# A change to a kernel

A Trainium2 kernel in Tile. Each change is traced through the code before it is run; then its result is given, and at the end why.

## The inputs

From the reference program:

~~~python
D_MODEL = 1024
BATCH = 1
SEQ = 1024
DEPTH = 1
MEM_LEN = 256
EPS = 1e-6
GLA_HEADS = 4
GLA_DK = 64
GLA_DV = 128
GLA_RANK = 16
GLA_TAU = 16.0
GLA_CHUNK = 64
SWA_HEADS = 8
SWA_KV_HEADS = 2
SWA_DH = 64
WINDOW = 128
REL_BUCKETS = 32
REL_MAX_DIST = 128
CROSS_HEADS = 4
CROSS_DH = D_MODEL // CROSS_HEADS
D_FF = 2816
CONV_WIDTH = 3
GLA_KW = GLA_HEADS * GLA_DK
GLA_VW = GLA_HEADS * GLA_DV
SWA_QW = SWA_HEADS * SWA_DH
SWA_KVW = SWA_KV_HEADS * SWA_DH
D_MIX = GLA_VW + SWA_QW
IN_SPLITS = (GLA_KW, GLA_KW, GLA_VW, GLA_VW, GLA_RANK, SWA_QW, SWA_KVW, SWA_KVW)
D_IN = 2320
kernel_name = "hybrid_gla_swa_parallel_heads"
_drawn_inputs = setup_inputs
def setup_inputs(seed: int = 0) -> dict:
    key = jax.random.key(seed)
    ks = jax.random.split(key, 24)
    f32 = jnp.float32
    def nrm(k, shape, scale):
        return jax.random.normal(k, shape, f32) * scale
    def gain(k, shape):
        return 1.0 + 0.02 * jax.random.normal(k, shape, f32)
    return {
        "x": nrm(ks[0], (BATCH, SEQ, D_MODEL), 1.0),
        "mem": nrm(ks[1], (BATCH, MEM_LEN, D_MODEL), 1.0),
        "norm_mix": gain(ks[2], (DEPTH, D_MODEL)),
        "w_in": nrm(ks[3], (DEPTH, D_MODEL, D_IN), D_MODEL ** -0.5),
        "w_alpha": nrm(ks[4], (DEPTH, GLA_RANK, GLA_KW), GLA_RANK ** -0.5),
        "b_alpha": nrm(ks[5], (DEPTH, GLA_KW), 0.1),
        "gla_gain": gain(ks[6], (DEPTH, GLA_DV)),
        "rel_bias": nrm(ks[7], (REL_BUCKETS, SWA_HEADS), 0.5),
        "sinks": nrm(ks[8], (DEPTH, SWA_HEADS), 0.5),
        "w_out": nrm(ks[9], (DEPTH, D_MIX, D_MODEL), D_MIX ** -0.5),
        "norm_cross": gain(ks[10], (DEPTH, D_MODEL)),
        "norm_mem": gain(ks[11], (DEPTH, D_MODEL)),
        "w_q_c": nrm(ks[12], (DEPTH, D_MODEL, D_MODEL), D_MODEL ** -0.5),
        "w_k_c": nrm(ks[13], (DEPTH, D_MODEL, D_MODEL), D_MODEL ** -0.5),
        "w_v_c": nrm(ks[14], (DEPTH, D_MODEL, D_MODEL), D_MODEL ** -0.5),
        "w_o_c": nrm(ks[15], (DEPTH, D_MODEL, D_MODEL), D_MODEL ** -0.5),
        "norm_ffn": gain(ks[16], (DEPTH, D_MODEL)),
        "w_up": nrm(ks[17], (DEPTH, D_MODEL, 2 * D_FF), D_MODEL ** -0.5),
        "conv_w": nrm(ks[18], (DEPTH, CONV_WIDTH, 2 * D_FF), CONV_WIDTH ** -0.5),
        "conv_b": nrm(ks[19], (DEPTH, 2 * D_FF), 0.01),
        "w_down": nrm(ks[20], (DEPTH, D_FF, D_MODEL), D_FF ** -0.5),
        "norm_final": gain(ks[21], (D_MODEL,)),
    }
def setup_inputs(seed=0):
    import zlib
    import numpy as np
    out = dict(_drawn_inputs(seed))
    spreads = {}
    factors = {'norm_mix': 3.032,
     'b_alpha': 2.792,
     'gla_gain': 6.208,
     'sinks': 28.939,
     'norm_cross': 8.0,
     'norm_mem': 8.0,
     'norm_ffn': 12.017,
     'conv_b': 24.029,
     'norm_final': 7.523}
    for name, (base, spread) in spreads.items():
        noise = np.random.default_rng([zlib.crc32(name.encode()), seed]).standard_normal(out[name].shape)
        drawn = base * np.exp(spread * noise) if base else spread * noise
        out[name] = __import__('jax').numpy.asarray(drawn.astype(out[name].dtype))
    for name, factor in factors.items():
        out[name] = (out[name] * factor).astype(out[name].dtype)
    return out
~~~

## The kernel

This version passes the check below. Parts that the changes do not touch are left out, as marked.

~~~python
# ... lines 1 to 3 stand in the diff
import concourse.bass as bass
import concourse.tile as tile
from concourse import mybir
from concourse.masks import make_identity
F32 = mybir.dt.float32
F32R = mybir.dt.float32r
BF16 = mybir.dt.bfloat16
I32 = mybir.dt.int32
AF = mybir.ActivationFunctionType
ALU = mybir.AluOpType
PSUM = bass.MemoryType.PSUM
DRAM = bass.MemoryType.DRAM
P = 128
T = 1024
D = 1024
NT = T // P
NK = D // P
MEM = 256
DFF = 2816
NJ = DFF // P
EPS = 1e-6
BUCKETS = 32
NREL = 383
NW = 6
NPLAIN = 3
# ... lines 29 to 31 left out
def rel_onehot():
    m = np.zeros((BUCKETS + 1, NREL), np.float32)
    for i in range(NREL):
# ... lines 35 to 37 left out
        elif n < 16:
# ... lines 39 to 43 left out
class Layer:
    def __init__(self, ctx, tc, a, out):
        self.tc, self.nc, self.a, self.out = tc, tc.nc, a, out
        e = ctx.enter_context
        self.const = e(tc.tile_pool(name="const", bufs=1))
        self.tiny = e(tc.tile_pool(name="tiny", bufs=3))
        self.dram = e(tc.tile_pool(name="dram", bufs=1, space=DRAM))
# ... lines 51 to 55 left out
    def pool(self, name, side="left"):
        with self.tc.tile_pool(name=name, bufs=1, side=side, reuse_waits="tile") as p:
            yield lambda tag, shape=(P, T), dt=F32, bufs=1: p.tile(list(shape), dt, name=self.name(tag), tag=tag,
                                                                  bufs=bufs)
    def wslot(self, s, shape=(P, NK, P)):
        return self.wnew("w", shape, F32R, NW)
    def stage(self, shape=(P, NK, P)):
        return self.wnew("st", shape, F32, 3)
    def small(self, s, shape, dt=F32, bufs=3):
        return self.tiny.tile(list(shape), dt, name=self.name(s), tag=s, bufs=bufs)
    def bc_tile(self, s):
        return self.const.tile([P, T], F32, name=self.name(s), tag="bc", bufs=1)
    @contextmanager
    def banks(self, **roles):
# ... lines 70 to 72 left out
    def bank(self, role):
        return self.psum.tile([P, 512], F32, name=self.name("ps" + role), tag=role, bufs=self.roles[role])
    def split(self, src, hi, lo, gain=None):
        nc = self.nc
        if gain is None:
            h = nc.scalar.copy(out=hi, in_=src)
            l = nc.vector.tensor_tensor(out=lo, in0=src, in1=hi.bitcast(F32), op=ALU.subtract)
        else:
            h = nc.scalar.mul(out=hi, in_=src, mul=gain)
            l = nc.vector.scalar_tensor_tensor(out=lo, in0=src, scalar=gain, in1=hi.bitcast(F32),
                                               op0=ALU.mult, op1=ALU.subtract)
        return h, l
    def load(self, pieces, shape=(P, NK, P), alloc=None, parts=1, gains=None):
        st = self.fetch(pieces, shape)
# ... lines 87 to 90 left out
        hi, lo = alloc("wh", shape), alloc("wl", shape)
# ... lines 92 to 95 left out
    def fetch(self, pieces, shape=(P, NK, P)):
        st = self.stage(shape)
        for dst, src in pieces:
# ... lines 99 to 103 left out
    def load_cols(self, w, c0, gains=None):
        return self.load(self.columns(w, c0), gains=gains)
    def mm3(self, out, lh, ll, rh, rl, start, stop):
        mm = self.nc.tensor.matmul
        mm(out, lhsT=lh, rhs=rh, start=start, stop=False)
        mm(out, lhsT=lh, rhs=rl, start=False, stop=False)
        mm(out, lhsT=ll, rhs=rh, start=False, stop=stop)
    def proj_t(self, w, act, evac, order=range(NK), role="F"):
        hi, lo = w
        order = list(order)
        for h in range(2):
            ps = self.bank(role)
            for k in order:
                xh, xl = act(k, h)
                self.mm3(ps, hi[:, k], lo[:, k], xh, xl, k == order[0], k == order[-1])
            evac(slice(512 * h, 512 * h + 512), ps)
    @staticmethod
    def whole(tiles):
        return lambda k, h: tuple(t[:, 512 * h:512 * h + 512] for t in tiles[k])
    def rsqrt(self, dst, ssq, n, width):
        nc = self.nc
        for f in self.rsqrt_steps(dst, ssq, n, width):
            f()
    def rsqrt_steps(self, dst, ssq, n, width):
        nc = self.nc
        v = self.small("rs_v", [P, 8])[:, :width]
        t = self.small("rs_t", [P, 8])[:, :width]
        y = self.small("rs_y", [P, 8])[:, :width]
        def guess():
            nc.vector.tensor_scalar(out=v, in0=ssq, scalar1=1.0 / n, scalar2=EPS, op0=ALU.mult, op1=ALU.add)
            nc.scalar.activation(out=t, in_=v, func=AF.Ln)
            nc.scalar.activation(out=y, in_=t, func=AF.Exp, scale=-0.5)
        def newton():
            nc.vector.tensor_tensor(out=t, in0=y, in1=y, op=ALU.mult)
            nc.vector.tensor_tensor(out=t, in0=t, in1=v, op=ALU.mult)
            nc.vector.tensor_scalar(out=t, in0=t, scalar1=-0.5, scalar2=1.5, op0=ALU.mult, op1=ALU.add)
            nc.vector.tensor_tensor(out=dst, in0=y, in1=t, op=ALU.mult)
        return guess, newton
    def sumsq(self, src, acc, n):
        junk = self.const.tile([P, T], BF16, name=self.name("junk"), tag="junk", bufs=1)
        self.nc.scalar.activation(out=junk[:, :n], in_=src, func=AF.Square, accum_out=acc)
    def broadcast_rows(self, cols, bc, halves=(0, 1), role="O"):
        nc = self.nc
        for h in halves:
            ps = self.bank(role)
            for i in range(4):
# ... lines 150 to 155 stand in the diff
        for i in range(NT):
            nc.tensor.matmul(ps[:, i:i + 1], lhsT=sq[:, i * P:(i + 1) * P], rhs=self.ones[:, 0:1],
                             start=True, stop=True)
        r = self.small("rstd", [P, NT])
        self.rsqrt(r, ps[:, :NT], D, NT)
        return r
    def act_set(self, s, after):
        with self.tc.issue_after(after.ins):
            self.nc.scalar.preload_act_table_set(s)
    def constants(self):
        nc, a, const = self.nc, self.a, self.const
        nc.scalar.preload_act_table_set(EXP_LN)
        self.ident = const.tile([P, P], F32, name="ident")
        make_identity(nc, self.ident)
        self.ones = const.tile([P, P], F32, name="ones")
        nc.vector.memset(self.ones, 1.0)
        rows = [("norm_mix", a["norm_mix"], 8), ("norm_mem", a["norm_mem"], 8), ("norm_cross", a["norm_cross"], 8),
                ("norm_ffn", a["norm_ffn"], 8), ("gla_gain", a["gla_gain"], 1), ("conv_b", a["conv_b"], 44),
                ("cw0", a["conv_w"][:, 0], 44), ("cw1", a["conv_w"][:, 1], 44), ("cw2", a["conv_w"][:, 2], 44)]
        self.vec = const.tile([P, 2 * P], F32, name="vec")
        self.col = {}
        self.vec_rows = rows
        self.vec_at = 0
    def vectors(self, group, new, queue):
        nc, base = self.nc, self.vec_at
        v = new("vrows", [P, P], bufs=2)
        at = 0
        for nm, src, n in group:
            queue.dma_start(out=v[at:at + n, :], in_=src.rearrange("o (n p) -> (o n) p", p=P))
            self.col[nm] = base + at
            at += n
        ps = self.bank("O")
        nc.tensor.transpose(ps[:, :at], v[:at, :], self.ident[:at, :at])
        nc.vector.tensor_copy(out=self.vec[:, base:base + at], in_=ps[:, :at])
        self.vec_at += at
# ... lines 191 to 202 left out
    def v(self, nm, i=0):
        c = self.col[nm] + i
        return self.vec[:, c:c + 1]
    def swa_bias(self, new):
# ... lines 207 to 212 left out
        ps = self.bank("O")
# ... lines 214 to 216 left out
        line = self.dram.tile([8, NREL], F32, name="line")
# ... lines 218 to 223 left out
        src = skew[:, 127:127 + P * (NREL - 1)].rearrange("h (q i) -> q h i", i=NREL - 1)
# ... lines 225 to 229 left out
        ps = self.bank("O")
# ... lines 231 to 238 left out
    def memory_rows(self):
        nc, a = self.nc, self.a
        rows = []
# ... lines 242 to 253 left out
    def memory_transposed(self, rows, new):
        nc = self.nc
        parts = [[new("wg", [P, 3, MEM], F32R, 8) for _ in range(2)] for _ in range(3)]
# ... lines 257 to 267 left out
    def memory_parts(self, new):
# ... lines 269 to 273 left out
        weights, banks, keys = {}, [], []
        def room():
            return new("la", [P, 2, 512], F32R, 2)
# ... lines 277 to 285 left out
        def prepare(n):
            if n < 8:
                c, k = 2 * (n // 4), 2 * (n % 4)
                shape, pieces = (P, 2, 512), [(lambda t: t, wv[:, k:k + 2, 256 * c:256 * c + 512])]
            else:
                shape, pieces = (P, NK, P), self.columns(a["w_k_c"][0], (n - 8) * P)
# ... lines 292 to 332 left out
        for k, (hi, lo) in enumerate(self.x):
# ... lines 334 to 353 left out
    def row_tile(self, i, weights, evac, role="F"):
        n, hs, ls = weights
        ps = self.bank(role)
# ... lines 357 to 365 left out
        def evac(i, ps):
            r = self.rstd[:, i:i + 1]
            nc.scalar.mul(out=self.ga[:, i], in_=ps[:, 0:16], mul=r)
            for d, c in ((self.sv, 16), (self.gva, 144)):
                nc.vector.tensor_scalar(out=d[:, i], in0=ps[:, c:c + P], scalar1=r, scalar2=None, op0=ALU.mult)
# ... lines 371 to 386 left out
        st = [load_weights(0, 3), load_weights(3, 6)]
# ... lines 388 to 391 left out
        self.rstd = self.const.tile([P, NT], F32, name="rstd_x")
# ... lines 393 to 411 left out
        with self.tc.manual_schedule(engines={e.PE, e.DVE, e.Activation}):
# ... lines 413 to 440 left out
        def evac(i, ps):
            self.nc.vector.tensor_scalar(out=self.gvb[i // 2][:, i % 2], in0=ps[:, :n],
                                         scalar1=self.rstd[:, i:i + 1], scalar2=None, op0=ALU.mult)
        ps = [self.bank(r) for r in "FFS"]
# ... lines 445 to 462 left out
        for _ in self.cols_parts(t, w, scale):
# ... lines 464 to 466 left out
        hi, lo = w
# ... lines 468 to 479 left out
        for tiles, tag, c0, n, scale in ((self.gk, "gk", 256, 2, 1.0), (self.gq, "gq", 0, 2, 0.125),
                                         (self.gr, "gr", 1024, 4, 1.0)):
# ... lines 482 to 488 left out
        self.sq = []
# ... lines 490 to 502 left out
        nc.scalar.copy(out=wal, in_=wf)
# ... lines 504 to 510 left out
        at = new("prob", [96, T], F32R, 4)
        halves = [slice(0, 512), slice(512, 1024)]
# ... lines 513 to 556 left out
        nc.scalar.copy(out=self.ke[:, g].rearrange("p i c -> p (i c)"), in_=pk)
# ... lines 558 to 566 left out
        parts = self.cols_gla(keep)
# ... lines 568 to 592 left out
        def parts(*which):
            for n in which:
                out[n] = multiply(n)
# ... lines 596 to 604 left out
        with self.tc.manual_schedule(engines={mybir.EngineType.DVE, mybir.EngineType.Activation}):
# ... lines 606 to 678 left out
        ps = [self.bank("S").rearrange("p (q t v) -> p q t v", q=2, t=2) for _ in range(2)]
# ... lines 680 to 687 left out
    def gla_states(self, i, state, ps, new, between=None):
# ... lines 689 to 717 left out
        mm = self.nc.tensor.matmul
# ... lines 719 to 733 left out
    def gla_norm(self, po, new, after=None):
# ... lines 735 to 768 left out
        sl = slice((i % 4) * P, (i % 4 + 2) * P)
# ... lines 770 to 772 left out
    def swa(self, new, fill):
        nc = self.nc
        self.ow_d = self.dram.tile([2, 2, 2, P, T], F32, name="ow_d")
        with self.tc.manual_schedule(engines={mybir.EngineType.PE}):
            probs, last = self.swa_softmax(0, new)
            for b in range(NT):
                done = probs
                if b < NT - 1:
                    probs, last = self.swa_softmax(b + 1, new)
# ... lines 782 to 790 left out
    def swa_softmax(self, b, new):
# ... lines 792 to 795 left out
        ps = [[self.bank("S").rearrange("p (t k) -> p t k", t=2) for _ in range(2)] for _ in range(2)]
# ... lines 797 to 803 left out
        for u in range(2):
# ... lines 805 to 813 left out
            us = slice(4 * u, 4 * u + 4)
# ... lines 815 to 817 left out
            for n in range(4):
                last = nc.scalar.activation(out=prob[:, n, :nk], in_=prob[:, n, :nk], func=AF.Exp,
# ... lines 820 to 822 left out
            last = nc.scalar.activation(out=es, in_=es, func=AF.Exp)
# ... lines 824 to 843 left out
    def swa_values(self, b, pts, new):
# ... lines 845 to 854 left out
        for s, t in enumerate(ow):
            for u in range(2):
                dst = self.ow_d[s, u, b // 4].rearrange("p (t q) -> p t q", t=2)[:, :, (b % 4) * P:(b % 4 + 1) * P]
                src = t[:, 256 * u:256 * u + 256].bitcast(F32).rearrange("p (t q) -> p t q", t=2)
                nc.gpsimd.dma_start(out=dst, in_=src)
    def swa_mix(self):
        for h in range(2):
            for u in range(2):
                hi, lo = (self.xnew("x", [P, 2, 512], F32R, 16) for _ in range(2))
# ... lines 864 to 868 left out
    def mix_out(self, new, hcnew):
        nc, a = self.nc, self.a
        w = a["w_out"][0]
        self.h1_d = self.dram.tile([NK, P, T], F32, name="h1_d")
        self.hc = []
        ss = self.bc_tile("ss")
        for j in range(NK):
            c = slice(j * P, (j + 1) * P)
            pieces = [(lambda t: t[:, 0:4], w[0:512, c].rearrange("(kt p) c -> p kt c", p=P))]
            for g in range(2):
                pieces.append((lambda t, g=g: t[64 * g:64 * g + 64, 4:8],
                               w[512 + 256 * g:768 + 256 * g, c].rearrange("(kt p) c -> p kt c", p=64)))
            if j % 2 == 0:
                self.hc.append(self.act_pair(hcnew))
            def evac(sl, ps, j=j):
                res = new("res", [P, 512], bufs=3)
                nc.gpsimd.dma_start(out=res, in_=self.xt_d[j, :, sl])
                hi, lo = self.hc[j // 2][sl.start // 512]
                self.add_residual(ps, res, ss[:, sl], j == 0, hi[:, j % 2], lo[:, j % 2], self.v("norm_cross", j), new)
                nc.gpsimd.dma_start(out=self.h1_d[j, :, sl], in_=res)
            with self.tc.issue_after(self.turned.ins), self.tc.issue_after(self.scaled.ins):
                self.proj_t(self.load(pieces), lambda k, h: self.mix[k, h], evac, order=(4, 5, 6, 7, 0, 1, 2, 3))
        self.ss_cross = ss
    @staticmethod
    def act_pair(new):
        return [Layer.act_part(new, h) for h in range(2)]
    @staticmethod
    def act_part(new, h):
        return tuple(new(f"act{h}", [P, 2, 512], F32R, 8) for _ in range(2))
    @staticmethod
    def paired(acts):
        return lambda k, h: tuple(t[:, k % 2] for t in acts[k // 2][h])
    def add_residual(self, ps, res, ss, first, hi, lo, gain, new):
        nc = self.nc
        nc.vector.tensor_tensor(out=res, in0=ps, in1=res, op=ALU.add)
        if hi is not None:
            self.split(res, hi, lo, gain)
        if first:
            nc.scalar.activation(out=ss, in_=res, func=AF.Square)
        else:
# ... lines 909 to 915 stand in the diff
        self.oc = []
        act = self.paired(self.hc)
        for h in range(4):
            q = [(new("q", dt=F32R, bufs=8), new("q", dt=F32R, bufs=8)) for _ in range(2)]
            kt = new("kv", [P, 2, 2, MEM], F32R, 4)
            vm = new("kv", [P, 2, 2, MEM], F32R, 4)
            nc.sync.dma_start(out=kt.bitcast(F32).rearrange("p s d m -> p (s d m)"), in_=self.k_d[h])
            nc.sync.dma_start(out=vm.bitcast(F32).rearrange("p s d m -> p (s d m)"), in_=self.v_d[h])
            for d in range(2):
                def evac(sl, ps, d=d):
                    self.split(ps, q[d][0][:, sl], q[d][1][:, sl])
                self.proj_t(self.load_cols(a["w_q_c"][0], (2 * h + d) * P), act, evac)
                if h == d == 0:
                    rc = self.rstd_of_sum(self.ss_cross)
# ... lines 930 to 937 stand in the diff
                        tk = slice((2 * g + i) * P, (2 * g + i + 1) * P)
                        for d in range(2):
                            self.mm3(ps[:, i], q[d][0][:, tk], q[d][1][:, tk], kt[:, 0, d], kt[:, 1, d],
                                     d == 0, d == 1)
                    mx = self.small("cmx", [P, 2])
                    nc.vector.tensor_reduce(out=mx, in_=ps, axis=mybir.AxisListType.X, op=ALU.max)
                    nc.vector.tensor_tensor(out=mx, in0=mx, in1=nrs[:, 2 * g:2 * g + 2], op=ALU.mult)
                    pr = cpnew("cp", [P, 2, MEM], bufs=3)
                    den = self.small("cden", [P, 2])
                    for i in range(2):
                        nc.scalar.activation(out=pr[:, i], in_=ps[:, i], func=AF.Exp, bias=mx[:, i:i + 1],
                                             scale=rs[:, 2 * g + i:2 * g + i + 1], accum_out=den[:, i:i + 1])
                    nc.vector.reciprocal(out=den, in_=den)
                    for i in range(2):
                        nc.vector.tensor_scalar(out=pr[:, i], in0=pr[:, i], scalar1=den[:, i:i + 1], scalar2=None,
                                                op0=ALU.mult)
                    pt = self.bank("T").rearrange("p (k q) -> p k q", k=2)
                    for k in range(2):
# ... lines 956 to 1015 stand in the diff
        self.s = [[] for _ in range(4)]
        for q in range(4):
            x0, x1 = self.h2[q], self.h2[4 + q]
            tt(out=x1[:, t1], in0=x0[:, t1], in1=x1[:, t1], op=ALU.add)
            tt(out=x0[:, t1], in0=x0[:, t0], in1=x0[:, t1], op=ALU.subtract)
            tt(out=x0[:, t0], in0=x1[:, t1], in1=x0[:, t0], op=ALU.subtract)
            tt(out=x1[:, t0], in0=x1[:, t0], in1=x0[:, t0], op=ALU.subtract)
            for n, t in enumerate((x1[:, t1], x0[:, t0], x0[:, t1], x1[:, t0])):
                self.s[n].append(t)
    def ffn_split_sums(self, hcnew, which):
        for n, half in which:
            parts = [self.act_part(hcnew, half) for _ in range(2)]
            dst = [(t[0][:, q], t[1][:, q]) for t in parts for q in range(2)]
            for src, (hi, lo) in zip(self.s[n - 1], dst):
                self.split(src, hi, lo)
            self.s[n - 1] = dst
# ... lines 1032 to 1068 stand in the diff
        b11, b21, b22, t1, t2, t3, t4 = weights
        s1, s2, s3, s4 = self.s
        def product(ps, b, a, first):
            for q in range(4):
                for n, (l, r) in enumerate(((0, 0), (0, 1), (1, 0))):
                    nc.tensor.matmul(ps, lhsT=b[l][:, q], rhs=a[q][r], start=first and q == 0 and n == 0,
                                     stop=first and q == 3 and n == 2, skip_group_check=not first)
        ug, uv = new("uy", bufs=4), new("uy", bufs=4)
        v1, u2, u3 = (xnew("c", [P, 512], bufs=4) for _ in range(3))
        p1, p6, p5 = (self.bank("FS"[j % 2]) for _ in range(3))
        t0, t1s = slice(0, 512), slice(512, 1024)
        product(p1, b11, self.ab[0, 0], True)
        nc.scalar.copy(out=v1, in_=p1)
        product(p6, t2, s2, True)
        tt(out=u2, in0=p6, in1=v1, op=ALU.add)
        product(p1, b21, self.ab[0, 1], False)
        nc.scalar.copy(out=ug[:, t0], in_=p1)
        product(p6, t3, s3, False)
        tt(out=u3, in0=p6, in1=v1, op=ALU.add)
        product(p5, t1, s1, True)
        tt(out=uv[:, t1s], in0=p5, in1=u3, op=ALU.add)
        product(p1, t4, self.ab[1, 1], True)
        tt(out=ug[:, t1s], in0=p1, in1=u3, op=ALU.add)
        product(p5, b22, s4, False)
        tt(out=uv[:, t0], in0=p5, in1=u2, op=ALU.add)
        return ug, uv
    def conv(self, u, j, new):
# ... lines 1096 to 1098 left out
        for s, nm in ((1, "cw1"), (2, "cw0")):
            nc.vector.scalar_tensor_tensor(out=y[:, s:], in0=u[:, :T - s], scalar=self.v(nm, j), in1=y[:, s:],
                                           op0=ALU.mult, op1=ALU.add)
        return y
    def ffn_up(self, j, us, new):
        nc = self.nc
        yg = self.conv(us[0], j, new)
        yv = self.conv(us[1], NJ + j, new)
        last = nc.scalar.activation(out=yg, in_=yg, func=AF.Silu)
        nc.vector.tensor_tensor(out=yg, in0=yg, in1=yv, op=ALU.mult)
        nc.gpsimd.dma_start(out=self.g_d[j], in_=yg)
        return last
    def down_loads(self, pre, hcnew):
        nc, n = self.nc, NJ // 2
        slots = iter([lambda: pre("pre", [P, 2, 512], F32, 6)] * 6 + [lambda: hcnew("act0", [P, 2, 512], F32, 8)] * 8 +
                     [lambda: hcnew("act1", [P, 2, 512], F32, 8)] * 8 +
                     [lambda: self.dnew("res", [P, 2, 512], F32, 17)] * 17)
        a = {(h, kh): [None] * n for h in range(2) for kh in range(2)}
        b = {(kh, c): [None] * n for kh in range(2) for c in range(2)}
        def fetch(x, key, k, tile, count):
            x[key][k:k + count] = [tile[:, q] for q in range(count)]
            if x is a:
                src = self.g_d[n * key[1] + k:n * key[1] + k + count, :, 512 * key[0]:512 * key[0] + 512]
                src = src.rearrange("k p t -> p k t")
            else:
                src = self.a["w_down"][0, (n * key[0] + k) * P:(n * key[0] + k + count) * P,
# ... lines 1125 to 1139 left out
    def ffn_down(self, pre, hcnew):
        nc, n = self.nc, NJ // 2
        tt = nc.vector.tensor_tensor
        sub, add, mult = ALU.subtract, ALU.add, ALU.mult
        a, b, blocks, ends, stream = self.down_loads(pre, hcnew)
        a11, a12, a21, a22 = a[0, 0], a[0, 1], a[1, 0], a[1, 1]
        b11, b12, b21, b22 = b[0, 0], b[0, 1], b[1, 0], b[1, 1]
# ... lines 1147 to 1152 left out
        def operand(src, new=None):
# ... lines 1154 to 1159 left out
        def product(ps, left, right, first, before=(), later=(), ops=(), tail=1, end=None):
            lows = {}
            def step(i, k, g, w):
                tk = slice(i * P, (i + 1) * P)
                for m, (l, r) in enumerate(((0, 0), (0, 1), (1, 0))):
                    nc.tensor.matmul(ps[i], lhsT=g[:, l, tk], rhs=w[:, r], start=first and k == 0 and m == 0,
                                     stop=first and k == n - 1 and m == 2, skip_group_check=not first)
            ops, later = list(ops), list(later)
            srcs = [None] * len(ops)
            def more(k):
                while len(srcs) <= min(k + 1, n - 1):
                    srcs.append((left(len(srcs)), right(len(srcs))))
                if len(ops) <= k < n:
                    new = pre if tail > 3 and k == n - 1 else None
                    ops.append(tuple(operand(t, new) for t in srcs[k]))
                    lows[k] = self.low
            more(0)
            for f in before:
                f()
            more(AHEAD - 1)
            for k in range(n):
                if k < n - tail:
                    for i in range(4):
                        step(i, k, *ops[k])
                elif k == n - tail:
                    for q in range(k, n):
                        more(q)
                    if end:
                        for f in later:
                            f()
                        end(lambda i: [step(i, q, *ops[q]) for q in range(n - tail, n)])
                        break
                    for i in range(4):
                        for q in range(k, n):
                            step(i, q, *ops[q])
                more(k + AHEAD)
                cut = len(later) // (n - k) if k < n - 1 else len(later)
                for f in later[:cut]:
                    f()
                later = later[cut:]
            return lows
# ... lines 1201 to 1229 left out
        def finish(t, r, done, dc, todo, tc, queue=nc.gpsimd):
# ... lines 1231 to 1233 left out
            def two():
                sl = slice(512 * tc, 512 * tc + 512)
# ... lines 1236 to 1273 left out
        def s1(k):
# ... lines 1275 to 1279 left out
        late = [half_row(c12[i], c11[i], i, 0) for i in range(4)]
        y = [self.bank(r) for r in "FSFS"]
        product(y, s1, lambda k: b11[k], True, done)
        def t2(k):
# ... lines 1284 to 1290 left out
        before = [snapshot(x[i], c22[i], 4 + i, 1) for i in range(4)]
# ... lines 1292 to 1298 left out
        def s4(k):
# ... lines 1300 to 1306 left out
        def end(bank):
            with self.tc.manual_schedule(engines={mybir.EngineType.PE, mybir.EngineType.DVE,
# ... lines 1309 to 1311 left out
                rows = [finish(i, factors[i][0], c11[i], 0, c12[i], 1, nc.scalar if i == 3 else nc.gpsimd)
                        for i in range(4)]
                for i in range(4):
# ... lines 1315 to 1320 left out
                    rows[i][0]()
                rows[3][1]()
        product(y, s4, lambda k: b22[k], False, [half_row(x[i], c21[i], 4 + i, 0) for i in range(4)], later, tail=4,
                end=end)
    def run(self):
        self.mix = {}
        wstack, psums = ExitStack(), ExitStack()
        self.wnew = wstack.enter_context(self.pool("wpool", "right"))
        xs = ExitStack()
        with xs:
            self.xnew = xs.enter_context(self.pool("xpool", "right"))
            with self.pool("keep") as keep:
                psums.enter_context(self.banks(F=2, S=4, O=2))
# ... lines 1334 to 1341 left out
                    self.gla_gates(keep, new)
                    self.cols_swa(new)
                    self.save_x(new)
                    self.gate_silu(self.swa(new, self.swa_fill(keep)))
                    first = self.row_weights([(640, 384)], range(4))
                with self.pool("p2") as new, self.tc.manual_schedule(engines={mybir.EngineType.PE}):
                    n, hs, ls = self.row_weights([(640, 384)], range(4, NK), lambda s, sh: new("wg", sh, F32R, 8))
                    rows = self.memory_rows()
                    self.rows_b(new, (n, first[1] + hs, first[2] + ls), self.memory_transposed(rows, new))
                    prepare, multiply = self.memory_parts(new)
                    xs.close()
                    self.xnew = xs.enter_context(self.pool("mix", "right"))
                    self.gla(new, prepare, multiply)
            hcs, o8s = ExitStack(), ExitStack()
            hcs.enter_context(self.pool("shift"))("shift", [P, 304])
            hcnew = hcs.enter_context(self.pool("hc"))
            o8 = o8s.enter_context(self.pool("o8"))
            with self.pool("p3") as new:
                self.mix_out(new, hcnew)
# ... lines 1361 to 1379 stand in the diff
                            self.ffn_sums()
                        silu = self.ffn_up(j - 1, us, new)
                        us = self.up_plain(weights, new)
                    self.ffn_split_sums(hcnew, ((2, 0), (1, 0)))
                    weights = self.up_weights(NPLAIN, wnew)
                    self.ffn_split_sums(hcnew, ((3, 1), (4, 1)))
                    silu = self.ffn_up(NPLAIN - 1, us, new)
                pre = pres.enter_context(self.pool("pre"))
                with self.pool("xy") as xnew:
                    for j in range(NPLAIN, NJ):
                        if j > NPLAIN:
                            weights = self.up_weights(j, wnew)
                        us = self.up_winograd(j, weights, new, xnew)
                        if j == NJ - 1:
                            down = self.ffn_down(pre, hcnew)
                            next(down)
                        silu = self.ffn_up(j, us, new)
            self.act_set(EXP_LN, silu)
            with wstack, hcs, pres, self.pool("res") as self.dnew:
                list(down)
_INS = ["x", "mem", "norm_mix", "w_in", "w_alpha", "b_alpha", "gla_gain", "rel_bias", "sinks", "w_out",
        "norm_cross", "norm_mem", "w_q_c", "w_k_c", "w_v_c", "w_o_c", "norm_ffn", "w_up", "conv_w", "conv_b",
        "w_down", "norm_final"]
def build(shapes):
    import concourse.bacc as bacc
    nc = bacc.Bacc("TRN2", target_bir_lowering=False, num_devices=1, dynamic_dma_scratch_size=1024)
    a = {n: nc.dram_tensor(f"in_{n}_dram", s, F32, kind="ExternalInput").ap() for n, s in shapes.items()}
    out = nc.dram_tensor("out_0_dram", (1, T, D), F32, kind="ExternalOutput").ap()
    with tile.TileContext(nc) as tc, ExitStack() as ctx:
        Layer(ctx, tc, a, out).run()
    return nc
def kernel(**inputs):
    from concourse.bass_utils import run_bass_kernel_spmd
    arrays = {n: np.ascontiguousarray(inputs[n]) for n in _INS}
    arrays["onehot"] = rel_onehot()
    nc = build({n: v.shape for n, v in arrays.items()})
    r = run_bass_kernel_spmd(nc, [{f"in_{n}_dram": v for n, v in arrays.items()}], core_ids=[0])
    return r.results[0]["out_0_dram"]
~~~

## The check

Each version is built for the chip and then run in the instruction-level simulator with its race detector on. The run must end, and the outputs must be finite and agree with the reference within bounds. A version can fail by a data race, a semaphore race, a deadlock, NaN or inf, wrong values, a read of memory that it has not written, or a refusal by the build. The simulator fills memory that was never written with NaN and refuses most reads of bytes that still belong to an earlier tile. Tile gives a tile its slot at its first write; tiles of one tag take their slots in the order in which the code first writes them, while other ready work may be reordered; a deadlock over slots is found when the kernel is built.

## Change 1, to the kernel above

~~~diff
--- before.py
+++ after.py
@@ -1,3 +1,4 @@
+import itertools
 import math
 from contextlib import ExitStack, contextmanager
 import numpy as np
@@ -150,6 +151,13 @@
                 nc.tensor.matmul(ps[:, i * P:(i + 1) * P], rhs=self.ident, start=True, stop=True,
                                  lhsT=cols[:, 4 * h + i:4 * h + i + 1].to_broadcast([P, P]))
             nc.scalar.copy(out=bc[:, 512 * h:512 * h + 512], in_=ps)
+    def rstd_half(self, r, sq, half):
+        ps = self.bank("O")
+        for i in range(4 * half, 4 * half + 4):
+            self.nc.tensor.matmul(ps[:, i:i + 1], lhsT=sq[:, i * P:(i + 1) * P], rhs=self.ones[:, 0:1],
+                                  start=True, stop=True)
+        sl = slice(4 * half, 4 * half + 4)
+        self.rsqrt(r[:, sl], ps[:, sl], D, 4)
     def rstd_of_sum(self, sq):
         nc = self.nc
         ps = self.bank("O")
@@ -909,7 +917,63 @@
             sq = new("sq", [P, 512], bufs=2)
             nc.scalar.activation(out=sq, in_=res, func=AF.Square)
             nc.vector.tensor_tensor(out=ss, in0=ss, in1=sq, op=ALU.add)
-    def cross(self, new, cpnew, o8):
+    def out_operands(self, new, hcnew):
+        tt = self.nc.vector.tensor_tensor
+        t0, t1 = slice(0, 512), slice(512, 1024)
+        x0, x1 = self.oc[:4], self.oc[4:]
+        self.wo = {n: [None] * 4 for n in ("a11", "a12", "a22", "s1", "s2", "s3", "s4")}
+        def pair(n, q):
+            if n in ("a11", "a12"):
+                return tuple(hcnew("act0", [P, 2, 512], F32R, 8) for _ in range(2))
+            if n in ("a22", "s3"):
+                return tuple(hcnew("act1", [P, 2, 512], F32R, 8) for _ in range(2))
+            tag, bufs = ("kv", 4) if n == "s4" else ("q", 8)
+            return tuple(new(tag, [P, 2, 512], F32R, bufs) for _ in range(2))
+        def split(n, q, tiles, sl):
+            hi, lo = pair(n, q)
+            for i in range(2):
+                self.split(tiles[q + i][:, sl], hi[:, i], lo[:, i])
+                self.wo[n][q + i] = (hi[:, i], lo[:, i])
+        def sums(q, out, x, y, op):
+            for i in (q, q + 1):
+                tt(out=out(i), in0=x(i), in1=y(i), op=op)
+        a11, a21 = (lambda i: x0[i][:, t0]), (lambda i: x0[i][:, t1])
+        a12, a22 = (lambda i: x1[i][:, t0]), (lambda i: x1[i][:, t1])
+        def combine(q, late):
+            sums(q, a22, a21, a22, ALU.add)
+            yield
+            sums(q, a21, a11, a21, ALU.subtract)
+            sums(q, a11, a22, a11, ALU.subtract)
+            yield
+            split("s2", q, x0, t0)
+            yield
+            split("s3", q, x0, t1)
+            yield
+            sums(q, a12, a12, a11, ALU.subtract)
+            yield
+            if late:
+                split("s1", 0, x1, t1)
+                split("s1", 2, x1, t1)
+            split("s4", q, x1, t0)
+            yield
+        def early():
+            for q in (0, 2):
+                split("a11", q, x0, t0)
+                yield
+            split("a12", 0, x1, t0)
+            yield
+            split("a22", 0, x1, t1)
+            yield
+            yield from combine(0, False)
+        def middle():
+            split("a12", 2, x1, t0)
+            yield
+        def late():
+            split("a22", 2, x1, t1)
+            yield
+            yield from combine(2, True)
+        return early, middle, late
+    def cross(self, new, cpnew, o8, hcnew):
         nc, a = self.nc, self.a
         rs = self.small("rs16", [P, NT], bufs=1)
         nrs = self.small("nrs16", [P, NT], bufs=1)
@@ -930,8 +994,17 @@
                     nc.vector.tensor_scalar(out=rs, in0=rc, scalar1=1.0 / 16, scalar2=None, op0=ALU.mult)
                     nc.vector.tensor_scalar(out=nrs, in0=rc, scalar1=-1.0 / 16, scalar2=None, op0=ALU.mult)
             oc = [o8("o8", bufs=8) for _ in range(2)]
+            side = iter(())
+            if h == 3:
+                self.oc += oc
+                early, middle, late = self.out_operands(new, hcnew)
+                side = early()
             for n in range(2):
                 pth, ptl = new("pt", [P, 2, 512], F32R, 4), new("pt", [P, 2, 512], F32R, 4)
+                if h == 3 and n == 1:
+                    weights = self.out_weights(0, new)
+                    next(weights)
+                    side = itertools.chain(side, middle())
                 for g in range(2 * n, 2 * n + 2):
                     ps = self.bank("S").rearrange("p (i k) -> p i k", i=2)
                     for i in range(2):
@@ -956,60 +1029,140 @@
                         for i in range(2):
                             nc.tensor.transpose(pt[:, k, i * P:(i + 1) * P], pr[:, i, k * P:(k + 1) * P], self.ident)
                     sl = slice(256 * (g % 2), 256 * (g % 2) + 256)
-                    self.split(pt, pth[:, :, sl], ptl[:, :, sl])
+                    marks = self.split(pt, pth[:, :, sl], ptl[:, :, sl])
+                    for _ in range(4):
+                        next(side, None)
                 for d in range(2):
                     ps = self.bank("O")
                     c = slice(P * d, P * d + P)
                     for k in range(2):
                         self.mm3(ps, vm[:, 0, k, c], vm[:, 1, k, c], pth[:, k], ptl[:, k], k == 0, k == 1)
                     nc.scalar.copy(out=oc[d][:, 512 * n:512 * n + 512], in_=ps)
-            self.oc += oc
-    def cross_out(self, new, sqnew, o8, hcnew):
-        nc, a = self.nc, self.a
-        sp = []
-        for t, (tag, bufs) in zip(self.oc, [("q", 8)] * 4 + [("kv", 4)] * 2 + [("pt", 4)] * 2):
-            hi, lo = new(tag, dt=F32R, bufs=bufs), new(tag, dt=F32R, bufs=bufs)
-            self.split(t, hi, lo)
-            sp.append((hi, lo))
+            if h < 3:
+                self.oc += oc
+        for _ in side:
+            pass
+        rest = late()
+        for _ in range(2):
+            next(rest)
+        with self.tc.issue_after(marks[0].ins), self.tc.issue_after(marks[1].ins):
+            weights = next(weights)
+        for _ in rest:
+            pass
+        return weights
+    def out_weights(self, j, new):
+        def room(tag, shape, dt, bufs):
+            return new("pt", [P, 2, 512], F32R, 4).rearrange("p a c -> p (a c)").rearrange("p (k c) -> p k c", c=P)
+        def halves():
+            t = room(None, None, None, None)
+            return iter((t[:, 0:4], t[:, 4:8]))
+        return self.block_weights(self.a["w_o_c"][0], 2 * j * P, (2 * j + 1) * P, room, halves)
+    def out_pair(self, j, weights, h, tmp, role, order, between):
+        nc = self.nc
+        tt, mm = nc.vector.tensor_tensor, nc.tensor.matmul
+        b11, b21, b22, w1, w2, w3, w4 = weights
+        left = dict(zip("1234567", (b11, b21, b22, w4, w1, w2, w3)))
+        right = dict(zip("1234567", (self.wo[n] for n in ("a11", "a12", "s4", "a22", "s1", "s2", "s3"))))
+        banks = [self.bank(role) for _ in range(3)]
+        at = dict(zip(order, (0, 1, 0, 2, 0, 2, 0) if j == 0 else (0, 1, 2, 0, 1, 2, 0)))
+        t0, t1 = slice(0, 512), slice(512, 1024)
+        v1, u2, s5 = (tmp("c", [P, 512], bufs=3) for _ in range(3))
+        def product(n):
+            ps = banks[at[n]]
+            new = n in "1456"
+            for q in range(4):
+                for i, (l, r) in enumerate(((0, 0), (0, 1), (1, 0))):
+                    mm(ps, lhsT=left[n][l][:, q], rhs=right[n][q][r], start=new and q == 0 and i == 0,
+                       stop=new and q == 3 and i == 2, skip_group_check=not new)
+            return ps
+        def out(i, sl, ps, u=None):
+            x = h[i][:, sl]
+            if u is not None:
+                tt(out=u, in0=ps, in1=u, op=ALU.add)
+                ps = u
+            tt(out=x, in0=ps, in1=x, op=ALU.add)
+            if j == 0 and i == sl.start // 512:
+                nc.scalar.activation(out=self.ss[:, sl], in_=x, func=AF.Square)
+            else:
+                sq = tmp("sq", [P, 512], bufs=1)
+                nc.scalar.activation(out=sq, in_=x, func=AF.Square)
+                tt(out=self.ss[:, sl], in0=self.ss[:, sl], in1=sq, op=ALU.add)
+        for n in order:
+            ps = product(n)
+            if n == "1":
+                nc.scalar.copy(out=v1, in_=ps)
+            elif n == "2":
+                out(0, t0, ps)
+            elif n == "3":
+                out(1, t0, ps, u2)
+            elif n == "5":
+                nc.scalar.copy(out=s5, in_=ps)
+            elif n == "6":
+                tt(out=u2, in0=ps, in1=v1, op=ALU.add)
+            elif n == "7":
+                tt(out=v1, in0=ps, in1=v1, op=ALU.add)
+                out(1, t1, v1, s5)
+                if j == 0:
+                    out(0, t1, banks[at["4"]], v1)
+            elif j:
+                out(0, t1, ps, v1)
+            next(between, None)
+    def out_rows(self, tile, half, tmp):
+        nc = self.nc
+        ps = self.bank("T")
+        for i in range(4):
+            nc.tensor.transpose(ps[:, i * P:(i + 1) * P], self.h2[tile][:, (4 * half + i) * P:(4 * half + i + 1) * P],
+                                self.ident)
+        t = tmp("h2r", [P, 4, P], bufs=2)
+        nc.scalar.copy(out=t, in_=ps)
+        nc.gpsimd.dma_start(out=self.h2_d[4 * half:4 * half + 4, :, tile * P:(tile + 1) * P].rearrange("i p c -> p i c"),
+                            in_=t)
+    def cross_out(self, new, tmp, o8, weights, bc):
         self.h2 = []
-        self.u = []
         self.h2_d = self.dram.tile([NT, P, T], F32, name="h2_d")
-        ss = self.bc_tile("ss")
-        for j in range(NK):
-            h1 = o8("o8", bufs=8)
-            nc.sync.dma_start(out=h1, in_=self.h1_d[j])
-            if j % 2 == 0:
-                self.u.append(self.act_pair(hcnew))
-            def evac(sl, ps, j=j, h1=h1):
-                hi, lo = self.u[j // 2][sl.start // 512]
-                self.add_residual(ps, h1[:, sl], ss[:, sl], j == 0, hi[:, j % 2], lo[:, j % 2], self.v("norm_ffn", j),
-                                  sqnew)
-            self.proj_t(self.load_cols(a["w_o_c"][0], j * P), self.whole(sp), evac)
-            self.h2.append(h1)
-            for g in range(2):
-                ps = self.bank("T")
-                for i in range(4):
-                    nc.tensor.transpose(ps[:, i * P:(i + 1) * P], h1[:, (4 * g + i) * P:(4 * g + i + 1) * P], self.ident)
-                t = sqnew("h2r", [P, 4, P], bufs=2)
-                nc.scalar.copy(out=t, in_=ps)
-                nc.gpsimd.dma_start(out=self.h2_d[4 * g:4 * g + 4, :, j * P:(j + 1) * P].rearrange("i p c -> p i c"),
-                                    in_=t)
-        self.rf = self.rstd_of_sum(ss)
-    def ffn_norm(self, anew):
+        self.ss = self.bc_tile("ss")
+        rf = self.small("rstd", [P, NT])
+        last = NK // 2 - 1
+        def rows(*which):
+            for tile, half in which:
+                self.out_rows(tile, half, tmp)
+                yield
+        for j in range(last + 1):
+            for _ in range(2):
+                self.h2.append(o8("o8", bufs=8))
+                self.nc.sync.dma_start(out=self.h2[-1], in_=self.h1_d[len(self.h2) - 1])
+            n = 2 * j - 2
+            between = rows(*[(n, 0), (n, 1), (n + 1, 0), (n + 1, 1)] if 0 < j < last else [])
+            self.out_pair(j, weights, self.h2[2 * j:], tmp, "FS"[j % 2], "1426573" if j == 0 else "1652734", between)
+            if j < last:
+                _, weights = self.out_weights(j + 1, new)
+        n = 2 * last - 2
+        for _ in rows((n, 0), (n, 1), (n + 1, 0), (n + 1, 1)):
+            pass
+        self.rstd_half(rf, self.ss, 0)
+        for _ in rows((n + 2, 0), (n + 3, 0), (n + 3, 1)):
+            pass
+        self.broadcast_rows(rf, bc, (0,), role="S")
+        for _ in rows((n + 2, 1)):
+            pass
+        self.rstd_half(rf, self.ss, 1)
+        self.broadcast_rows(rf, bc, (1,), role="F")
+    def ffn_norm(self, anew, hcnew, bc):
         self.ab = {}
-        for h, kh in ((1, 0), (1, 1), (0, 0), (0, 1)):
+        for h, kh in ((0, 0), (0, 1), (1, 0), (1, 1)):
             sl = slice(512 * h, 512 * h + 512)
-            blk = None
-            if (h, kh) != (1, 0):
+            if (h, kh) == (1, 0):
+                parts = [self.act_part(hcnew, 1) for _ in range(2)]
+                self.ab[h, kh] = [(t[0][:, q], t[1][:, q]) for t in parts for q in range(2)]
+            else:
                 blk = anew("a", [P, 4, 512], F32R, 6), anew("a", [P, 4, 512], F32R, 6)
                 self.ab[h, kh] = [(blk[0][:, q], blk[1][:, q]) for q in range(4)]
             for q in range(4):
                 k = 4 * kh + q
                 x = self.h2[k][:, sl]
-                self.nc.vector.scalar_tensor_tensor(out=x, in0=x, scalar=self.v("norm_ffn", k), in1=self.bc[:, sl],
+                self.nc.vector.scalar_tensor_tensor(out=x, in0=x, scalar=self.v("norm_ffn", k), in1=bc[:, sl],
                                                     op0=ALU.mult, op1=ALU.mult)
-                if blk:
-                    self.split(x, *self.ab[h, kh][q])
+                self.split(x, *self.ab[h, kh][q])
     def ffn_sums(self):
         tt = self.nc.vector.tensor_tensor
         t0, t1 = slice(0, 512), slice(512, 1024)
@@ -1032,37 +1185,43 @@
     def plain_weights(self, j):
         return [self.load_cols(self.a["w_up"][0], c0) for c0 in (j * P, DFF + j * P)]
     def up_plain(self, w, new):
-        act = self.paired(self.u)
         us = [new("uy", bufs=4) for _ in range(2)]
         for h in range(2):
-            for (wh, wl), u, role in zip(w, us, "FS"):
-                ps = self.bank(role)
-                for k in range(NK):
-                    self.mm3(ps, wh[:, k], wl[:, k], *act(k, h), k == 0, k == NK - 1)
-                sl = slice(512 * h, 512 * h + 512)
-                self.nc.vector.tensor_tensor(out=u[:, sl], in0=ps, in1=self.bc[:, sl], op=ALU.mult)
+            banks = [self.bank(role) for role in "FS"]
+            for k in range(NK):
+                for (wh, wl), ps in zip(w, banks):
+                    self.mm3(ps, wh[:, k], wl[:, k], *self.ab[h, k // 4][k % 4], k == 0, k == NK - 1)
+            for u, ps in zip(us, banks):
+                self.nc.scalar.copy(out=u[:, 512 * h:512 * h + 512], in_=ps)
         return us
     def up_weights(self, j, wnew):
+        def halves():
+            return iter([wnew("w2", [P, 4, P], F32R, 4) for _ in range(2)])
+        _, weights = self.block_weights(self.a["w_up"][0], j * P, DFF + j * P, wnew, halves)
+        return weights
+    def block_weights(self, w, cg, cv, wnew, halves):
         nc = self.nc
         tt = nc.vector.tensor_tensor
-        src = self.a["w_up"][0].rearrange("(kt p) c -> p kt c", p=P)
+        src = w.rearrange("(kt p) c -> p kt c", p=P)
         g, v = self.stage(), self.stage()
-        nc.sync.dma_start(out=g, in_=src[:, :, j * P:(j + 1) * P])
-        nc.sync.dma_start(out=v, in_=src[:, :, DFF + j * P:DFF + (j + 1) * P])
+        nc.sync.dma_start(out=g, in_=src[:, :, cg:cg + P])
+        nc.sync.dma_start(out=v, in_=src[:, :, cv:cv + P])
         def parts(t, slot):
             hi, lo = slot(), slot()
             self.split(t, hi, lo)
             return [(hi[:, c:c + 4], lo[:, c:c + 4]) for c in range(0, t.shape[1], 4)]
         lo4, hi4 = slice(0, 4), slice(4, 8)
         b11, b21 = parts(g, lambda: self.wslot("w"))
-        b22, = parts(v[:, hi4], lambda: wnew("w2", [P, 4, P], F32R, 4))
+        b22 = halves()
+        b22, = parts(v[:, hi4], lambda: next(b22))
         tt(out=g[:, lo4], in0=v[:, lo4], in1=g[:, lo4], op=ALU.subtract)
         tt(out=v[:, lo4], in0=v[:, hi4], in1=v[:, lo4], op=ALU.subtract)
         tt(out=v[:, hi4], in0=v[:, hi4], in1=g[:, lo4], op=ALU.subtract)
         tt(out=g[:, hi4], in0=g[:, hi4], in1=v[:, hi4], op=ALU.subtract)
+        t1, t4 = parts(g, lambda: self.wslot("w"))
+        yield
         t3, t2 = parts(v, lambda: wnew("wx", [P, NK, P], F32R, 2))
-        t1, t4 = parts(g, lambda: self.wslot("w"))
-        return b11, b21, b22, t1, t2, t3, t4
+        yield b11, b21, b22, t1, t2, t3, t4
     def up_winograd(self, j, weights, new, xnew):
         nc = self.nc
         tt = nc.vector.tensor_tensor
@@ -1361,19 +1520,22 @@
         self.g_d = self.dram.tile([NJ, P, T], F32, name="g_d")
         psums.close()
         with self.banks(F=3, S=3, T=1, O=1):
+            sqs = ExitStack()
             with self.pool("p4", "right") as new:
                 with self.pool("cp") as cpnew:
-                    self.cross(new, cpnew, o8)
-                with self.pool("sq") as sqnew:
-                    self.cross_out(new, sqnew, o8, hcnew)
+                    weights = self.cross(new, cpnew, o8, hcnew)
+                sqnew = sqs.enter_context(self.pool("sq"))
+                bc = sqnew("bc")
+                with self.tc.manual_schedule(engines={mybir.EngineType.PE}):
+                    self.cross_out(new, sqnew, o8, weights, bc)
             pres = ExitStack()
-            with self.pool("a", "right") as anew, self.pool("u", "right") as new, \
-                    self.pool("wx", "right") as wnew:
+            with self.pool("a", "right") as anew, self.pool("u", "right") as new, ExitStack() as wxs:
                 with o8s:
-                    self.bc = self.bc_tile("rbf")
-                    self.broadcast_rows(self.rf, self.bc, role="T")
-                    us = self.up_plain(self.plain_weights(0), new)
-                    self.ffn_norm(anew)
+                    weights = self.plain_weights(0)
+                    with sqs:
+                        self.ffn_norm(anew, hcnew, bc)
+                    wnew = wxs.enter_context(self.pool("wx", "right"))
+                    us = self.up_plain(weights, new)
                     for j in range(1, NPLAIN):
                         weights = self.plain_weights(j)
                         if j == 1:
~~~

### Trace

1. Hunks in order.
 - `import itertools`.
 - `rstd_half`: one "O" bank, four of its columns, and half of an `r` tile.
 - `out_operands`: splits and Winograd sums of `self.oc` into tags act0, act1, q and kv.
 - `cross`: runs these pieces inside and right after head 3, calls `out_weights(0, new)` on tags pt, w and st, and returns weights.
 - `out_pair`: seven products in three F or S banks, with tags c and sq.
 - `out_rows`: bank T, tag h2r, `h2_d`.
 - `cross_out`: four pairs, `self.ss`, `rf`, `bc`.
 - `ffn_norm`: also fills `ab[1, 0]`, in act1.
 - `up_plain`: reads `self.ab`.
 - `block_weights`: a generator with two yields.
 - `run`: pool "sq" outlives "p4", and "wx" opens later.

2. `block_weights` algebra. With g = (B11, B21) and v = (B12, B22), the in-place lines give g.lo = B12-B11 = T1, v.lo = B22-B12 = T3, v.hi = B22-T1 = T2 and g.hi = B21-T2 = T4. `t1, t4 = parts(g...)` and `t3, t2 = parts(v...)` match. Does `lambda: next(b22)` see the rebound name? `parts` takes both slots before the assignment to `b22,`, so it still sees the iterator. `_, weights =` unpacks exactly two yields. In `cross`, the first `next` gives None and the second gives the tuple.

3. `combine(q)`. x1.t1 = A21+A22 = S1, then x0.t1 = A11-A21 = S3, x0.t0 = S1-A11 = S2, x1.t0 = A12-S2 = S4. Is each original split before being overwritten? For q=0, `early` splits a11 (q 0 and 2), a12 and a22 first. For q=2, a11 came in `early`, a12 in `middle` and a22 at the start of `late`. S1 is split only in `late`, from x1.t1, which nothing alters after the sum. The parameter `late` shadows the function name harmlessly.

4. Is head 3's output read too soon? `early` touches only x0 (heads 0 and 1) and x1[0..1] (head 2). It has 4+6 = 10 yields, and n=0 makes 2*4 = 8 `next` calls. `middle` is chained only at n=1 and reads x1[2..3].t0, which `nc.scalar.copy(out=oc[d][:, 512 * n...` wrote at n=0. The `next` calls of n=1 use up the rest, so `for _ in side` finds nothing left. `late` reads t1 after the n=1 copies. All of these are traced in program order, so the read follows the write.

5. Slots for operands.
 - act0: a11 4 + a12 4 = 8. act1: a22 4 + s3 4 = 8. The old occupants are `hc`, whose last readers are head 3's query projections, traced before.
 - q: head 3 holds 4, head 2's 4 are free, and s2 at q=0 takes 2. In `late`, s2 takes 2 and s1 takes 4, so 8 in all once head 3's q tiles are read.
 - kv: kt and vm 2, s4 at q=0 2, and the last 2 wait for kt and vm.
 - No waited-for reader depends on the waiting write.

6. pt has 4 slots. At n=1, `next(weights)` writes one pt tile (b22 hi and lo) before `pth`, `ptl` are first written. Head 3's n=0 pair holds 2, b22 takes 1, pth takes 1, and ptl waits for the n=0 value matmuls. Do those matmuls need ptl of n=1? They read only the n=0 tiles and vm, so there is no cycle. Then t3 and t2 need hi and lo, one from the last free slot and one from n=1's pair after its matmuls.
 - For pair 1, b22 takes the fourth slot and the others wait on pair 0, whose products need nothing from pair 1.
 - w: 4 of 6 are live, and the next pair's second two wait on the current pair. st: g and v are 2 of 3.
 - `issue_after(marks[..].ins)` places the second half behind an already traced split, on its own engines. That split depends on no t2 or t3.

7. `out_pair`, j=0, order 1,4,2,6,5,7,3 in banks 0,1,0,2,0,2,0. Bank 0 gets P1, then +P2 and is read as C11. It restarts with P5, is copied to `s5`, then +P3. Bank 2 gets P6, then +P7. Bank 1 keeps P4. v1 = P1, u2 = P1+P6, v1 = P1+P6+P7, C22 = v1+s5, C21 = P4+v1, C12 = P5+P3+u2. All are right.
 For j>0, order 1,6,5,2,7,3,4 in banks 0,1,2,0,1,2,0: 2 follows 1, 7 follows 6 and 3 follows 5, each in its own bank, and 4 restarts bank 0 after C11 is read. The starting products are exactly "1456". The Trainium skill's PSUM page says that a first matmul clears bits over the whole bank. Each restart comes when the bank's older sum is finished, so none is broken.

8. Does any Vector operation have two PSUM inputs, of which that page says the second reads as zeros? Every `in1` is v1, u2, s5, x or ss in SBUF. This closes.

9. `self.ss`. At j=0, out(0,t0) and out(1,t1) write it first, by Square. out(0,t1) follows the latter within branch "7", and out(1,t0) comes at "3". Each half is initialised before it is added to. Tag bc's old tile `ss_cross` was last read in `rstd_of_sum` at h=d=0.

10. Rows. j=1 writes tiles 0,1, j=2 writes 2,3, and after the loop 4,5, then (6,0),(7,0),(7,1),(6,1): 16 pieces. Each tile is finished by then, and `ffn_norm` scales h2 later. `rstd_half(1)` writes and reads columns 4 to 7 only. `broadcast_rows` for h reads rf columns 4h..4h+3, just written. PE in code order waits on work traced earlier, such as the weight splits and the Vector and Scalar work of earlier products, and F, S, T and O are released by Vector and Scalar work. The three c tiles are first written as v1, u2, s5 and are all released by their pair.

11. `ffn_norm` and `up_plain`. The scale now includes the gain and 1/rms, so a plain copy out is right where a multiply by `bc` stood. Tag a: three blocks times 2 = 6. `ab[1,0]` takes 4 act1 slots once a22 and s3 are done. `self.ab[h, k // 4][k % 4]` covers all k. Do `ffn_split_sums` for (3,1),(4,1), needing 8 act1, collide? They follow the last `up_plain`, the last reader of `ab[1,0]`. Winograd uses only the three blocks in "a".

12. Space in bytes per partition. const (visible) 8224, tiny about 640, shift 1216: 10080. Cross-out phase: + hc 65536 + o8 32768 + sq (bc 4096, c 6144, sq 2048, h2r 4096) 16384 + p4 65536 + wpool 36864 = 227168. The limit of 224 KiB less 1024 is 228352, which is close, and hidden small tiles count too. The unchanged Winograd phase gives a bound: 10080 + hc 65536 + pre 24576 + xy 8192 + wpool 36864 + a 49152 + uy 16384 + w2 and wx 16384 = 227168, with the same hidden const and tiny. The norm phase, hc + o8 + sq + wpool + a + uy, is again 227168. After sq closes and wx opens it is the same. Nothing exceeds a peak already reached.

13. Pool order. On the left are hc, o8, sq. cp closes before sq opens, and `with sqs` closes before o8s. On the right p4 closes before a, and wx is on top when it closes. `bc` is last read in `ffn_norm`, inside `with sqs`. Lines left out could still name `self.u` or `self.bc`; no printed line does.

14. Weighing: algebra, bank reuse, slots and space all close. The riskiest access is `ab[1, 0]` in act1 beside the sums, closed by the two `ffn_split_sums` calls standing after the last `up_plain`. The next is the tight space, closed by the equal Winograd peak. One extra level of Winograd on fp32 hi/lo pairs adds only small rounding. The forecast is a pass.

Verdict before the run: it passes the check (chance of passing: 87 in 100).

### Result

The version passed the check. It also gave the right result on a Trainium2 chip.

## Why change 1 passed

A near version deadlocked:

~~~text
DeadlockException: Deadlock detected!
Tile pt911_5379 (needed by I-5409, InstTensorTensor from kernel.py::80) is waiting for a slot of tag 'pt' of pool 'p4' (bufs=4); all of that tag's slots are held by pt905_5363, pt906_5370, pt907_5371, pt910_5378.
Tile o8962_5660 (needed by I-5661, InstDMACopy from kernel.py::1125) is waiting for a slot of tag 'o8' of pool 'o8' (bufs=8); all of that tag's slots are held by o8781_4661, o8782_4662, o8827_4947, o8828_4948, o8873_5233, o8874_5234, o8943_5524, o8944_5526.
Tile psT925_5447 (needed by I-5448, InstMatmult from kernel.py::1029) is waiting for a slot of tag 'T' of pool 'psum711' (bufs=1); all of that tag's slots are held by psT916_5403.
[cut]
~~~

From that version to this one (the hunks that bear on the fault; 3 others are left out):

~~~diff
--- before.py
+++ after.py
@@ -1001,8 +1001,9 @@
                 side = early()
             for n in range(2):
+                pth, ptl = new("pt", [P, 2, 512], F32R, 4), new("pt", [P, 2, 512], F32R, 4)
                 if h == 3 and n == 1:
                     weights = self.out_weights(0, new)
+                    next(weights)
                     side = itertools.chain(side, middle())
-                pth, ptl = new("pt", [P, 2, 512], F32R, 4), new("pt", [P, 2, 512], F32R, 4)
                 for g in range(2 * n, 2 * n + 2):
                     ps = self.bank("S").rearrange("p (i k) -> p i k", i=2)
@@ -1029,5 +1030,5 @@
                             nc.tensor.transpose(pt[:, k, i * P:(i + 1) * P], pr[:, i, k * P:(k + 1) * P], self.ident)
                     sl = slice(256 * (g % 2), 256 * (g % 2) + 256)
-                    self.split(pt, pth[:, :, sl], ptl[:, :, sl])
+                    marks = self.split(pt, pth[:, :, sl], ptl[:, :, sl])
                     for _ in range(4):
                         next(side, None)
@@ -1040,5 +1041,12 @@
             if h < 3:
                 self.oc += oc
-        for _ in itertools.chain(side, late()):
+        for _ in side:
+            pass
+        rest = late()
+        for _ in range(2):
+            next(rest)
+        with self.tc.issue_after(marks[0].ins), self.tc.issue_after(marks[1].ins):
+            weights = next(weights)
+        for _ in rest:
             pass
         return weights
@@ -1210,7 +1219,8 @@
         tt(out=v[:, hi4], in0=v[:, hi4], in1=g[:, lo4], op=ALU.subtract)
         tt(out=g[:, hi4], in0=g[:, hi4], in1=v[:, hi4], op=ALU.subtract)
+        t1, t4 = parts(g, lambda: self.wslot("w"))
+        yield
         t3, t2 = parts(v, lambda: wnew("wx", [P, NK, P], F32R, 2))
-        t1, t4 = parts(g, lambda: self.wslot("w"))
-        return b11, b21, b22, t1, t2, t3, t4
+        yield b11, b21, b22, t1, t2, t3, t4
     def up_winograd(self, j, weights, new, xnew):
         nc = self.nc
~~~

The easiest place to break was tag `pt` (4 slots) in head 3, where w_o_c weights and attention transposes share it. `out_weights` needs three `pt` tiles: one for both b22 halves and two for `parts(v, ...)`, that is t3 and t2. All three are last read by `out_pair`, after the value matmuls.

The near version wrote all three before n == 1's `pth` and `ptl`. From the naming order, the holders pt905, pt906, pt907 and pt910 are likely b22, the two `parts(v, ...)` tiles and `pth`. pt911, wanted by an InstTensorTensor, is likely `ptl`. `out_pair` could free no weight slot until attention ended, and attention needed `ptl`. The `o8` and `T` waits likely follow from that block.

The bare `yield` before `t3, t2 = parts(v, ...)` now holds the last two back until after `marks`, the last `pth`/`ptl` split. At n == 1 only b22, `pth` and `ptl` are needed beside the older pair, which its value matmuls release. t3 and t2 then take the spare slot and one freed by the final value matmuls. Moving the `tile()` calls up takes no slot, because the check says that a slot goes to the first write.

That slot rule comes from the check, and the cycle from the message and the code.

The trace in hindsight. Step 6 decided it: it counted the older pair, b22, `pth`, `ptl`, then t3 and t2, and found no cycle. Step 8 has one false item: "Every `in1` is v1, u2, s5, x or ss". `ss` is `in0` in the running sum and `in1` there is `sq`, also an SBUF tile, so the conclusion holds. Step 14 named `ab[1, 0]` as riskiest, while the near version broke at `pt`. The sums of step 12 recount to 227168 in each phase, but rest on hidden const, tiny and pool tiles. The doubt in step 13 about left-out uses of `self.u` or `self.bc` is settled by the passing run. So is the rounding guess of step 14, within the check's bounds. The chip run gave the right result too.

To carry over. When prefetched weights borrow a tag from a running stage, count slots in first-write order. Any borrowed tile whose readers come after that stage must leave enough slots for the stage's remaining tiles.
